# A change to a kernel

A Trainium2 kernel in Tile. Each change is traced through the code before it is run; then its result is given, and at the end why.

## The inputs

From the reference program:

~~~python
D_MODEL = 1024
BATCH = 1
SEQ = 512
DEPTH = 2
N_MIXERS = 4
HEAD_DIM = 64
ROPE_THETA = 500000.0
ROT_DIM = HEAD_DIM // 4
Q_BLOCK = 128
A_HEADS = 16
A_KV_HEADS = 4
A_WINDOW = 128
B_HEADS = 16
B_Q_RANK = 384
B_KV_RANK = 256
B_NOPE = 64
B_ROPE = 32
B_V = 64
C_HEADS = 16
C_KV_HEADS = 4
C_CMP_LEN = 32
C_CMP_STRIDE = 16
C_CMP_HIDDEN = 128
C_SEL_LEN = 64
C_N_SEL = 16
C_WINDOW = 512
D_HEADS = 8
D_SUB = 64
M_GROUPS = 4
M_PER_GROUP = 8
M_EXPERTS = M_GROUPS * M_PER_GROUP
M_TOPK = 2
M_HIDDEN = 512
LN_EPS = 1e-5
RMS_EPS = 1e-6
D_MIX = D_MODEL
N_GROUPS = 4
GROUP_WIDTH = D_MIX // N_GROUPS
N_HEADS_GROUP = GROUP_WIDTH // HEAD_DIM
CONF_KERNEL = 31
SHORT_KERNEL = 3
FFN_KERNEL = 3
D_FF = 2816
BLOCK_Q = 128
RET_CHUNK = 128
ROPE_BASE = 10000.0
NORM_EPS = 1e-6
N_IN_SLICES = 12
D_IN = N_IN_SLICES * GROUP_WIDTH
_drawn_inputs = setup_inputs
def setup_inputs(seed=0):
    out = dict(first_inputs(seed))
    for name, value in second_inputs(seed + 1).items():
        if name != "x":
            out[name + "_2"] = value
    return out
def setup_inputs(seed=0):
    import zlib
    import numpy as np
    out = dict(_drawn_inputs(seed))
    spreads = {}
    factors = {'b_q_norm': 7.01, 'b_kv_norm': 3.987, 'conf_dw_b_2': 2.848, 'conf_ln_b_2': 5.999}
    for name, (base, spread) in spreads.items():
        noise = np.random.default_rng([zlib.crc32(name.encode()), seed]).standard_normal(out[name].shape)
        drawn = base * np.exp(spread * noise) if base else spread * noise
        out[name] = jnp.asarray(drawn.astype(out[name].dtype))
    for name, factor in factors.items():
        out[name] = (out[name] * factor).astype(out[name].dtype)
    return out
~~~

## The kernel

This version passes the check below. Parts that the changes do not touch are left out, as marked.

~~~python
import math
from contextlib import ExitStack
import numpy as np
import concourse.bass as bass
import concourse.tile as tile
from concourse import mybir
from concourse.bass import ds
F32 = mybir.dt.float32
F32R = mybir.dt.float32r
BF16 = mybir.dt.bfloat16
I32 = mybir.dt.int32
U32 = mybir.dt.uint32
# ... lines 13 to 15 left out
PSUM = bass.MemoryType.PSUM
T = 512
D = 1024
NT = 4
# ... lines 20 to 34 left out
SB_PLAN = (0, 0, ("s", 6), (2, 0), 0, 1, (2, 2), 1, (3, 3), 1, (1, 2), 0, (2, 3), 0, (1, 3), 1, (2, 3), 1, (4, 3))
def host_constants():
    c = {}
    f = np.float32
    pos = np.arange(T, dtype=f)
    def rope_table(inv):
        ang = (pos[:, None] * inv[None, :].astype(f)).astype(f).astype(np.float64)
        cos, sin = np.cos(ang).astype(f), np.sin(ang).astype(f)
        t = np.stack([np.concatenate([cos, cos], 1), np.concatenate([-sin, sin], 1)], 1)
        n = t.shape[2]
        return np.ascontiguousarray(t.reshape(NT, 128, 2, n).transpose(1, 0, 2, 3).reshape(128, NT * 2 * n))
    def inv_rope(rot):
        half = rot // 2
        return (f(1.0) / np.power(f(500000.0), np.arange(half, dtype=f) * f(2.0 / rot), dtype=f)).astype(f)
    c["t_rope_a"] = rope_table(inv_rope(16))
    c["t_rope_b"] = rope_table(inv_rope(32))
    c["t_rot"] = rope_table(np.power(f(10000.0), -np.arange(0, 64, 2, dtype=f) / f(64), dtype=f))
    i = np.arange(128)
    prev = np.where(i[None, :] > i[:, None], 0.0, -BIG).astype(f)
    tri = np.where(i[None, :] <= i[:, None], 0.0, -BIG).astype(f)
    stri = np.where(i[None, :] < i[:, None], 0.0, -BIG).astype(f)
    c["t_ident"] = np.eye(128, dtype=f)
    c["t_mask_a"] = np.concatenate([prev, tri], 1)
    c["t_mask_b"] = np.concatenate([np.zeros((128, 384), f), tri], 1)
    c["t_mask_s"] = np.concatenate([np.zeros((128, 384), f), stri], 1)
    c["t_upper"] = (i[:, None] < i[None, :]).astype(f)
    c["t_ones"] = np.ones((128, 128), f)
    c["t_iota"] = np.broadcast_to(np.arange(1, CAP + 1, dtype=f), (128, CAP)).copy()
    c["t_desc"] = np.broadcast_to(np.arange(8, 0, -1, dtype=f), (128, 8)).copy()
    c["t_blk"] = (i[:, None] // 64 == i[None, :] // 64).astype(f) / f(64)
    blk2 = np.zeros((128, 2), f)
    blk2[:64, 0] = 1.0 / 64
    blk2[64:, 1] = 1.0 / 64
    c["t_blk2"] = blk2
    x = np.arange(T)[None, :] - i[:, None]
    dec = []
    for h in range(4):
        lg = math.log1p(-2.0 ** (-5.0 - h))
        dec.append(np.where(x >= 0, np.exp(np.maximum(x, 0) * lg) * 0.125, 0.0))
    c["t_decay"] = np.stack(dec).astype(f)
    return c
class XT:
    def __init__(self, b, n):
        self.tiles = []
        self.grow(b, n)
    def grow(self, b, n):
        for i in range(0, n, 2):
            if n - i >= 2:
                self.tiles.append((b.bt([128, 2, T], F32R, "xh"), b.bt([128, 2, T], F32R, "xl")))
            else:
                t = b.bt([128, 2, T], F32R, "xhl")
                self.tiles.append((t[:, 0:1], t[:, 1:2]))
    def pair(self, k):
        return self.tiles[k // 2]
    def __getitem__(self, k):
        h, l = self.tiles[k // 2]
        return h[:, k % 2], l[:, k % 2]
class Build:
    def __init__(self, tc, I, out, ctx):
        self.tc, self.nc, self.I, self.out = tc, tc.nc, I, out
        nc = self.nc
        pool = lambda n, **k: ctx.enter_context(tc.tile_pool(name=n, bufs=1, **k))
        self.cst = pool("cst")
        self.bigp = pool("bigp")
        self.wtp = pool("wtp")
        self.smp = pool("smp")
        self.rt = pool("rt")
        self.psp = pool("psp", space=PSUM)
        ctx.enter_context(tc.manual_schedule())
        self.live = self.stream = self.n = 0
        self.queue, self.ready, self.taken = [], [], []
        self.prep_as = PREP["a"]
        self.h = [self.cst.tile([128, D], F32, name=f"h{c}") for c in range(NT)]
        self.mhalf = self.cst.tile([128, 1], F32, name="mhalf")
        self.junk = self.cst.tile([128, 512], BF16, name="junk")
        nc.vector.memset(self.mhalf, -0.5)
        self.tq, self.pre_q, self.deferred = [], iter(()), []
        self.bg = iter(())
    def late_consts(self):
        for n, w in (("ones", 128), ("iota", CAP), ("desc", 8), ("upper", 128), ("blk", 128), ("blk2", 2)):
# ... lines 115 to 120 stand in the diff
        return t
    def nm(self, p):
        self.n += 1
        return f"{p}{self.n}"
    def bt(self, shape, dt=F32, name="b"):
        self.live += 1
        assert self.live <= NB, "big slots"
        return self.bigp.tile(shape, dt, name=self.nm(name), tag="big", bufs=NB)
    def free(self, n=1):
        self.live -= n
        assert self.live >= 0
        self.pump()
    def wt(self, shape, dt=F32, name="w"):
        return self.wtp.tile(shape, dt, name=self.nm(name), tag="wt", bufs=NWT)
    def sm(self, cols, name="s"):
        if cols <= 16:
            return self.smp.tile([128, cols], F32, name=self.nm(name), tag="sm", bufs=32)
        return self.smp.tile([128, cols], F32, name=self.nm(name), tag="sml", bufs=5)
    def ps(self, shape, name="p", dt=F32):
        return self.psp.tile(shape, dt, name=self.nm(name), tag="ps", bufs=8)
    def push(self, specs, cap):
        self.queue.extend((sp, cap) for sp in specs)
        self.pump()
    def recap(self, cap):
        self.queue = [(sp, cap) for sp, _ in self.queue]
        self.pump()
    def pump(self):
        while self.queue:
            (parts, shape, split), cap = self.queue[0]
            cost = 2 if split else 1
            if self.live + cost + split > NB or self.stream + cost > cap:
                return
            self.queue.pop(0)
            self.live += cost
            self.stream += cost
            st = self.bigp.tile(shape, F32, name=self.nm("st"), tag="big", bufs=NB)
            for dst, src in parts:
                self.nc.sync.dma_start(dst(st), src)
            self.ready.append([st, split, cost, 0])
    def split(self, e, eng=None):
        nc = self.nc
        assert self.live < NB, "big slots"
        st, _, _, _ = e
        shape = list(st.shape)
        hi = self.bigp.tile(shape, F32R, name=self.nm("hi"), tag="big", bufs=NB)
        lo = self.bigp.tile(shape, F32R, name=self.nm("lo"), tag="big", bufs=NB)
        nc.scalar.activation(hi, st, AF.Copy)
        (eng or nc.gpsimd).tensor_tensor(out=lo, in0=st, in1=hi.bitcast(F32), op=ALU.subtract)
        e[0], e[1] = (hi, lo), False
    def part(self, name):
        self.prep_as = PREP[name]
        self.recap(self.prep_as[3])
    def prep(self, n=None, age=None, look=None):
        d = self.prep_as
        n, age, look = (d[i] if x is None else x for i, x in enumerate((n, age, look)))
        for e in self.ready[:look]:
            if n and e[1] and e[3] >= age:
                self.split(e)
                n -= 1
            e[3] += 1
    def take(self):
        assert self.ready, (self.live, self.stream)
        if self.ready[0][1]:
            self.split(self.ready[0], self.nc.vector)
        t, _, cost, _ = self.ready.pop(0)
        self.taken.append(cost)
        return t
    def done(self):
        n = sum(self.taken)
        self.taken = []
        self.stream -= n
        self.free(n)
    def spec(self, ap, k0, nk, c0, n):
        src = ap[k0 * 128:(k0 + nk) * 128, c0:c0 + n].rearrange("(k p) c -> p k c", p=128)
        return ([(lambda t: t, src)], [128, nk, n], True)
    def spec_tm(self, ap, c0, n=512, ks=None):
        ks = list(range(ap.shape[0] // 128)) if ks is None else ks
        return [self.spec(ap, ks[i], min(2, len(ks) - i), c0, n) for i in range(0, len(ks), 2)]
    def mm3(self, p, ah, al, bh, bl, first, last):
        nc = self.nc
# ... lines 201 to 203 left out
    def tm_block(self, xT, order, consume, n=512, lag=None, late=False, hooks={}):
# ... lines 205 to 208 left out
        for t in range(NT):
            s = slice(t * 128, (t + 1) * 128)
# ... lines 211 to 213 left out
            for i, k in enumerate(order):
# ... lines 215 to 229 left out
    def tm_block_k(self, xT, order, consume, n=512, pre=None):
        pp = [self.ps([128, 512])[:, :n] for _ in range(NT)]
        for i, k in enumerate(order):
            if i % 2 == 0:
                hi, lo = self.take()
            for t in range(NT):
                if pre and i == 0:
                    pre(t)
                s = slice(t * 128, (t + 1) * 128)
# ... lines 239 to 260 left out
    def rstd(self, var, eps, out=None):
        nc = self.nc
        n = var.shape[1]
        r = self.sm(n)
# ... lines 265 to 277 left out
    def ln_chunk(self, c, gb, between=None, st=None):
        nc = self.nc
        h = self.h[c]
        if st is None:
            st = self.sm(12)
            self.ln_half(c, 0, st)
        self.ln_half(c, 1, st)
        mv = self.sm(2)
# ... lines 286 to 290 left out
        for s in (slice(0, 512), slice(512, 1024)):
            nc.vector.scalar_tensor_tensor(h[:, s], h[:, s], r, gb[1][:, s], op0=ALU.mult, op1=ALU.add)
    def rstd2(self, ss, eps):
        nc = self.nc
        r = self.sm(1)
# ... lines 296 to 299 left out
    def ln_parts(self, c, gb, su):
        nc = self.nc
        h = [self.h[c][:, q * 512:(q + 1) * 512] for q in range(2)]
        nm, v = self.sm(1), self.sm(2)
        nc.vector.tensor_scalar(nm, su[:, 0:1], su[:, 1:2], -1.0 / D, op0=ALU.add, op1=ALU.mult)
        for q in range(2):
            nc.scalar.activation(self.junk, h[q], AF.Square, bias=nm, accum_out=v[:, q:q + 1])
# ... lines 307 to 309 left out
        for q in range(2):
            nc.vector.scalar_tensor_tensor(x[q], h[q], nm, gb[0][:, q * 512:(q + 1) * 512], op0=ALU.add, op1=ALU.mult)
# ... lines 312 to 315 left out
    def t_chunk(self, srcs, c):
# ... lines 317 to 320 left out
        s = slice(c * 128, (c + 1) * 128)
        for j in range(2):
            p = self.ps([128, 4, 128])
            for k in range(4):
                nc.tensor.transpose(p[:, k], srcs[j][:, k * 128:(k + 1) * 128], self.ident)
# ... lines 326 to 334 left out
    def rope(self, x, tab, nh, half):
        nc = self.nc
        n = nh * half * 2
        tmp = self.sm(n) if n <= 128 else self.wt([128, n], F32, "rp")
        tmp = tmp.rearrange("p (h d) -> p h d", d=2 * half)
        cos = tab[:, 0:1, :].to_broadcast([128, nh, 2 * half])
        s0 = tab[:, 1:2, 0:half].to_broadcast([128, nh, half])
        s1 = tab[:, 1:2, half:2 * half].to_broadcast([128, nh, half])
        nc.vector.tensor_tensor(out=tmp[:, :, 0:half], in0=x[:, :, half:2 * half], in1=s0, op=ALU.mult)
        nc.vector.tensor_tensor(out=tmp[:, :, half:2 * half], in0=x[:, :, 0:half], in1=s1, op=ALU.mult)
        nc.vector.tensor_tensor(out=x, in0=x, in1=cos, op=ALU.mult)
        nc.vector.tensor_tensor(out=x, in0=x, in1=tmp, op=ALU.add)
    def step(self, n=1):
        for _ in range(n):
            next(self.bg, None)
    def weave(self, *gens):
        gens = list(gens)
        while gens:
            for g in list(gens):
                try:
                    next(g)
                except StopIteration:
                    gens.remove(g)
    def specs_a(self):
# ... lines 359 to 362 left out
        for half in range(2):
            for gp in range(2):
                v = wo[gp * 512:(gp + 1) * 512, half * 512:(half + 1) * 512].rearrange("(q f d) c -> q d f c", q=2, f=4)
# ... lines 366 to 368 left out
    def layer_a(self):
        nc, I = self.nc, self.I
        s, o = self.specs_a()
        x = I["x"][0]
        self.ident = self.const("t_ident", [128, 128])
# ... lines 374 to 378 left out
        rt = self.sm(128)
        nc.sync.dma_start(rt, I["t_rope_a"])
        rt = rt.rearrange("p (a b c) -> p a b c", a=NT, b=2)
# ... lines 382 to 384 left out
        sink = self.sm(16)
# ... lines 386 to 390 left out
        def eat(dst, nh):
            def f(t, p):
                d = dst[t // 2][:, t % 2]
                nc.scalar.copy(d, p)
                self.rope(d[:, :nh * 64].rearrange("p (h d) -> p h d", d=64)[:, :, 0:16], rt[:, t], nh, 8)
# ... lines 396 to 408 left out
        next(q0)
# ... lines 410 to 417 left out
        def tr_q(q):
            qTs = [self.bt([128, 2, T], F32, "qT") for _ in range(2)]
            qT.extend(qTs[j // 2][:, j % 2] for j in range(4))
            for j in range(4):
                p = self.ps([128, T])
                for t in range(NT):
                    nc.tensor.transpose(p[:, t * 128:(t + 1) * 128], qq[q][t // 2][:, t % 2, j * 128:(j + 1) * 128], self.ident)
                (nc.vector.tensor_copy if j % 2 else nc.scalar.copy)(qT[4 * q + j], p)
        def tr_k(g):
            p = self.ps([128, T])
            for t in range(NT):
                nc.tensor.transpose(p[:, t * 128:(t + 1) * 128], kd[t // 2][:, t % 2, g].rearrange("p a d -> p (a d)"), self.ident)
            (nc.vector.tensor_copy if g % 2 else nc.scalar.copy)(kT[g], p)
        next(q0)
        next(q0)
# ... lines 433 to 437 left out
        next(q1)
# ... lines 439 to 445 left out
        def S_(u, mid=None):
# ... lines 447 to 450 left out
            bs = slice(b * 128, (b + 1) * 128)
            mx, nm, es, sums = self.sm(8), self.sm(8), self.sm(8), self.sm(8)
            hs = slice(8 * q, 8 * q + 8)
            P[u] = {}
            for g in range(2):
                pe = [self.ps([128, 2, 256]) for _ in range(2)]
                for m in range(2):
                    for i in range(2):
                        r = slice(i * 64, (i + 1) * 64)
# ... lines 460 to 469 left out
            nc.vector.scalar_tensor_tensor(nm, mx, scale, sink[:, hs], op0=ALU.mult, op1=ALU.max)
            nc.vector.tensor_tensor(out=es, in0=sink[:, hs], in1=nm, op=ALU.subtract)
            nc.vector.tensor_scalar(nm, nm, -1.0, None, op0=ALU.mult)
            st[u] = nm, es, sums
        def E_(u, i):
            nm, es, sums = st[u]
            for h in range(4 * i, 4 * i + 4):
                x = P[u][h]
                nc.scalar.activation(x, x, AF.Exp, bias=nm[:, h:h + 1], scale=scale, accum_out=sums[:, h:h + 1])
            if i:
                nc.scalar.activation(es, es, AF.Exp)
        def N_(u):
            nm, es, sums = st.pop(u)
# ... lines 483 to 492 left out
        def PT_(u):
            PT[u] = []
            nkb = width(u) // 128
            for gi in range(2):
                for kb in range(nkb):
                    pt = self.ps([128, 4, 128])
                    for hh in range(4):
                        nc.tensor.transpose(pt[:, hh], P[u][4 * gi + hh][:, kb * 128:(kb + 1) * 128], self.ident)
                    y = self.wt([128, 4, 128], F32, "PT")
                    (nc.vector.tensor_copy if kb else nc.scalar.copy)(y, pt)
# ... lines 503 to 516 left out
        def O_(u):
            q, b = u // 4, u % 4
            po = out.pop(u)
            bs = slice(b * 128, (b + 1) * 128)
            self.split_to(*((*(x[:, :, bs] for x in oT.pair(4 * q + k)), po[:, k:k + 2]) for k in (0, 2)))
        S_(0)
        E_(0, 0)
        E_(0, 1)
        next(q1)
        N_(0)
        S_(1)
        E_(1, 0)
        def attend():
            for u in range(8):
                if u == 2:
                    tr_q(1)
                    oT.grow(self, 4)
                    gb.extend([self.brow(I["ln_g"][0, 0]), self.brow(I["ln_b"][0, 0])])
                PT_(u)
                if u < 7:
                    E_(u + 1, 1)
                if u < 6:
                    S_(u + 2, lambda: N_(u + 1))
                elif u == 6:
                    N_(7)
                if u:
                    O_(u - 1)
                if u == 0:
                    next(q1)
                if u == 1:
                    for _ in q1:
                        pass
                    self.free(8)
                    self.part("a")
                yield
                PV_(u)
                if u < 6:
                    E_(u + 2, 0)
            O_(7)
            yield
        self.proj_ln(oT, gb, attend(), {6: 1, 7: 1}, 12)
        self.free(8)
    def proj_ln(self, oT, gb, side, at, nfree):
        nc = self.nc
        st = [self.sm(12) for _ in range(NT)]
        def eat(half):
            def f(t, p):
                hc = self.h[t][:, half * 512:(half + 1) * 512]
                nc.vector.scalar_tensor_tensor(hc, hc, ALPHA, p, op0=ALU.mult, op1=ALU.add)
                if half:
                    self.ln_chunk(t, gb, st=st[t])
                    self.after(t)
                else:
                    self.ln_half(t, 0, st[t])
            return f
        k8 = list(range(8))
        main = self.tm_block_k(oT, k8, eat(0))
        for i, _ in enumerate(side):
            for _ in range(at.get(i, 0)):
                next(main)
        for _ in main:
            pass
        self.free(nfree)
        self.recap(NB)
        for _ in self.tm_block(oT, k8, eat(1), hooks=self.hooks):
            pass
        self.free(2)
    def specs_moe(self, l):
        g, u, d = self.I["moe_w_gate"][l], self.I["moe_w_up"][l], self.I["moe_w_down"][l]
        s = []
        for p in range(NE // 2):
            for w in (g, u):
                for k in (0, 2, 4, 6):
                    for e in (2 * p, 2 * p + 1):
                        s.append(([(lambda t: t, w[e].rearrange("(p k) c -> p k c", k=8)[:, k:k + 2])], [128, 2, 512], False))
            for k in range(4):
                for e in (2 * p, 2 * p + 1):
                    s.append(([(lambda t: t, d[e].rearrange("(p k) c -> p k c", k=4)[:, k:k + 1])], [128, 1, 1024], False))
        return s
    def moe_begin(self, l):
# ... lines 597 to 603 stand in the diff
        self.rg = {n: t(n, w) for n, w in (("gl", 4), ("gy", 4), ("es", 8), ("m8", 8), ("ee", 16), ("top", 2), ("sel", 32), ("R", 32))}
        self.R = self.rg["R"]
        self.st0 = {"P": self.wt([128, NT, 2 * CAP], F32R, "P"), "px": [self.ps([128, 64, 8]) for _ in range(2)]}
        self.xr, self.pl = {}, {}
    def moe_x(self, c):
        nc = self.nc
        xs = self.xr[c] = []
        for j in range(2):
            p = self.ps([128, 4, 128])
            for k in range(4):
                d0 = (4 * j + k) * 128
                nc.tensor.transpose(p[:, k], self.h[c][:, d0:d0 + 128], self.ident)
            x = self.wt([128, 4, 128], F32, "xr")
            nc.scalar.copy(x, p)
            xs.append(x)
# ... lines 619 to 627 stand in the diff
        el = pl[:, 4:36].rearrange("p (g e) -> p g e", e=8)
        gm, gf = (g["top"][:, c, i:i + 1] for i in range(2))
        gy, es, m8, ee, sel = (g[n][:, c] for n in ("gy", "es", "m8", "ee", "sel"))
        ge = [128, 4, 8]
        nc.vector.tensor_reduce(gm, pl[:, 0:4], axis=AX, op=ALU.max)
        yield
        nc.vector.scalar_tensor_tensor(gy, pl[:, 0:4], gm, self.desc[:, 0:4], op0=ALU.is_equal, op1=ALU.mult)
        yield
        nc.vector.tensor_reduce(gf, gy, axis=AX, op=ALU.max)
        yield
        gyb = gy[:, :, None].to_broadcast(ge)
        t32 = self.rtile([128, 4, 8])
        nc.vector.scalar_tensor_tensor(t32, gyb, gf, el, op0=ALU.is_equal, op1=ALU.mult)
        yield
        nc.scalar.copy(g["gl"][:, c], pl[:, 0:4])
        nc.vector.tensor_reduce(es, t32.rearrange("p g e -> p e g"), axis=AX, op=ALU.add)
        yield
        nc.vector.max(m8, es)
        yield
        ix = self.rt.tile([128, 8], U32, name=self.nm("ix"), tag="ix", bufs=4)
        nc.vector.max_index(ix, m8, es)
        yield
        sh = [128, 2, 8]
        ee = ee.rearrange("p (i e) -> p i e", i=2)
        nc.vector.scalar_tensor_tensor(ee, ix[:, 0:2, None].to_broadcast(sh), 1.0, self.iota[:, None, 0:8].to_broadcast(sh),
                                       op0=ALU.add, op1=ALU.is_equal)
        yield
        e12 = self.sm(8)
        nc.vector.tensor_tensor(out=e12, in0=ee[:, 0], in1=ee[:, 1], op=ALU.add)
        yield
        nc.vector.scalar_tensor_tensor(sel.rearrange("p (g e) -> p g e", e=8), gyb, gf, e12[:, None, :].to_broadcast(ge),
                                       op0=ALU.is_equal, op1=ALU.mult)
        yield
    def moe_rank(self, c):
        nc, sel = self.nc, self.rg["sel"]
        pr = self.ps([128, 2, 32])
        for d in range(c):
            nc.tensor.matmul(pr, self.ones, sel[:, d:d + 1].to_broadcast([128, 2, 32]), start=(d == 0), stop=False)
        yield
        nc.tensor.matmul(pr, self.upper, sel[:, c:c + 2], start=(c == 0), stop=False)
        nc.tensor.matmul(pr[:, 1], self.ones, sel[:, c], start=False, stop=True)
        yield
        yield
        nc.vector.scalar_tensor_tensor(self.R[:, c:c + 2], pr, 1.0, sel[:, c:c + 2], op0=ALU.add, op1=ALU.mult)
        yield
        sh = [128, 2, 2, CAP]
        nc.vector.tensor_tensor(out=self.st0["P"][:, c:c + 2].rearrange("p c (e j) -> p c e j", e=2),
                                in0=self.R[:, c:c + 2, 0:2, None].to_broadcast(sh),
                                in1=self.iota[:, None, None, :].to_broadcast(sh), op=ALU.is_equal)
        yield
    def moe_parts(self, c):
        nc = self.nc
        nc.scalar.activation(self.hh[c], self.h[c], AF.Copy)
        nc.gpsimd.tensor_tensor(out=self.hl[c], in0=self.h[c], in1=self.hh[c].bitcast(F32), op=ALU.subtract)
    def rtile(self, shape):
        n = int(np.prod(shape[1:]))
        t = self.rt.tile([128, n], F32, name=self.nm("r"), tag="rs" if n <= 32 else "rb", bufs=5 if n <= 32 else 1)
        if len(shape) == 3:
            return t.rearrange("p (a b) -> p a b", a=shape[1])
        return t.rearrange("p (a b c) -> p a b c", a=shape[1], b=shape[2])
    def moe_weights(self):
        nc, g = self.nc, self.rg
        g4, e8, ge = [128, NT, 4], [128, NT, 8], [128, NT, 4, 8]
        col = lambda i: g["top"][:, :, i]
        bc = lambda x, sh: x[:, :, None].to_broadcast(sh)
        gl, gy, m8 = g["gl"], g["gy"], g["m8"]
        e1, e2 = g["ee"][:, :, 0:8], g["ee"][:, :, 8:16]
        nc.vector.tensor_tensor(out=gl, in0=gl, in1=bc(col(0), g4), op=ALU.subtract)
        nc.scalar.activation(gl, gl, AF.Exp)
        r = self.sm(NT)
        nc.vector.tensor_tensor(out=r, in0=m8[:, :, 1], in1=m8[:, :, 0], op=ALU.subtract)
        nc.scalar.activation(r, r, AF.Exp)
        nc.vector.tensor_tensor(out=gy, in0=gy, in1=bc(col(1), g4), op=ALU.is_equal)
        gs = self.sm(NT)
        nc.vector.tensor_reduce(gs, gl, axis=AX, op=ALU.add)
        nc.vector.reciprocal(gs, gs)
        w1 = self.sm(NT)
        nc.vector.tensor_scalar(w1, r, 1.0, None, op0=ALU.add)
        nc.vector.reciprocal(w1, w1)
        nc.vector.tensor_tensor(out=w1, in0=w1, in1=gs, op=ALU.mult)
# ... lines 708 to 714 left out
        Wt = self.rt.tile([128, NT, 32, 3], BF16, name=self.nm("Wt"), tag="Wt")
# ... lines 716 to 730 left out
    def moe_pick(self, st, c, j):
        for n, src in enumerate((self.hh, self.hl)):
            self.nc.tensor.matmul(st["px"][j], st["P"][:, c], src[c][:, j * 512:(j + 1) * 512],
                                  start=(c == 0 and n == 0), stop=(c == NT - 1 and n == 1))
    def moe_xg(self, st, j):
# ... lines 736 to 738 left out
        for kh in range(2):
            o, i = st["xg"][kh][:, :, j * 64:(j + 1) * 64], st["px"][j][:, :, kh * 4:(kh + 1) * 4].rearrange("s p k -> s k p")
            (nc.vector.tensor_copy if j else nc.scalar.copy)(o, i)
# ... lines 742 to 748 left out
    def moe_back(self, st):
# ... lines 750 to 753 left out
            nc.tensor.matmul(pw, P16[:, c], st["W"][:, c], start=(c == 0), stop=(c == NT - 1))
        ws = self.sm(1)
        for e in range(2):
            r = slice(e * 64, (e + 1) * 64)
            nc.vector.tensor_reduce(ws[r], pw[r, e], axis=AX, op=ALU.add)
        pc = self.ps([128, NT, 128], dt=BF16)
        for c in range(NT):
            nc.tensor.transpose(pc[:, c], P16[:, c], self.ident16)
        C = self.wt([128, NT, 128], F32R, "C")
        nc.scalar.copy(C, pc)
        st.update(ws=ws, C=C)
    def moe_xT(self, st):
        nc = self.nc
        st["xT"] = []
        for kh in range(2):
            p = self.ps([128, 4, 128])
            for k in range(4):
                nc.tensor.transpose(p[:, k], st["xg"][kh][:, k], self.ident)
            x = self.wt([128, 4, 128], F32, "xT")
            (nc.vector.tensor_copy if kh else nc.scalar.copy)(x, p)
            st["xT"].append(x)
    def moe_in(self, st, take):
        nc = self.nc
        p = self.ps([128, 512])
        for k in range(0, 8, 2):
            we = [take(), take()]
            for kk in (k, k + 1):
                for e in range(2):
                    r = slice(e * 64, (e + 1) * 64)
                    nc.tensor.matmul(p[r], st["xT"][kk // 4][:, kk % 4, r], we[e][:, kk - k], start=(kk == 0), stop=(kk == 7))
            self.done()
        return p
    def moe_gate(self, st, take):
        p = self.moe_in(st, take)
        st["sg"] = self.wt([128, 512], F32, "sg")
        self.nc.scalar.activation(st["sg"], p, AF.Silu)
    def moe_up(self, st, take):
        p = self.moe_in(st, take)
        hid = st["hid"] = self.wt([128, 4, 128], F32, "hid")
        self.nc.vector.tensor_tensor(out=hid.rearrange("s k p -> s p k"), in0=st["sg"].rearrange("s (p k) -> s p k", k=4),
                                     in1=p.rearrange("s (p k) -> s p k", k=4), op=ALU.mult)
    def moe_hT(self, st):
        nc = self.nc
        p = self.ps([128, 4, 128])
        for k in range(4):
            nc.tensor.transpose(p[:, k], st["hid"][:, k], self.ident)
        st["hT"] = self.wt([128, 4, 128], F32, "hT")
        nc.scalar.copy(st["hT"], p)
    def moe_down(self, st, take):
        nc = self.nc
        pd = [self.ps([128, 512]) for _ in range(2)]
        for k in range(4):
            we = [take(), take()]
            for j in range(2):
                for e in range(2):
                    r = slice(e * 64, (e + 1) * 64)
                    nc.tensor.matmul(pd[j][r], st["hT"][:, k, r], we[e][:, 0, j * 512:(j + 1) * 512], start=(k == 0), stop=(k == 3))
            self.done()
        st["y"] = []
        for j in range(2):
            yh, yl = self.wt([128, 512], F32R, "yh"), self.wt([128, 512], F32R, "yl")
            nc.scalar.activation(yh, pd[j], AF.Copy, scale=st["ws"])
            nc.vector.scalar_tensor_tensor(yl, pd[j], st["ws"], yh.bitcast(F32), op0=ALU.mult, op1=ALU.subtract)
            st["y"].append((yh, yl))
    def moe_combine(self, st, first, last=None):
        nc = self.nc
        for i in range(8):
            j, c = (i % 2, i // 2) if last else (i // 4, i % 4)
            yh, yl = st["y"][j]
            py = self.ps([128, 512])
            nc.tensor.matmul(py, st["C"][:, c], yh, start=True, stop=False)
            nc.tensor.matmul(py, st["C"][:, c], yl, start=False, stop=True)
            hc = self.h[c][:, j * 512:(j + 1) * 512]
            if not last:
                nc.vector.scalar_tensor_tensor(hc, hc, ALPHA if first else 1.0, py, op0=ALU.mult, op1=ALU.add)
                continue
            if not j:
                su = self.sm(2)
            nc.vector.scalar_tensor_tensor(hc, hc, 1.0, py, op0=ALU.mult, op1=ALU.add, accum_out=su[:, j:j + 1])
            if j:
# ... lines 834 to 847 stand in the diff
            self.ready.insert(16 + c, [t, False, 0, 0])
        self.weave(self.moe_route(0), self.moe_route(1))
        r2 = self.moe_rank(2)
        self.weave(self.moe_rank(0), self.moe_route(2), self.moe_route(3))
        next(r2)
        for j in range(2):
            self.moe_pick(st, 0, j)
            self.moe_pick(st, 1, j)
        self.weave(r2)
        for j in range(2):
            self.moe_pick(st, 2, j)
            self.moe_pick(st, 3, j)
            self.moe_xg(st, j)
        self.moe_xT(st)
        self.moe_p16(st)
        self.moe_weights()
    def moe_main(self, l, before, last):
        nc = self.nc
        np_ = NE // 2
        self.moe_start()
        sts = [{"R": self.R[:, :, 2 * p:2 * p + 2], "W": self.Wt[:, :, 2 * p:2 * p + 2]} for p in range(np_)]
        sts[0].update(self.st0)
        for p, st in enumerate(sts):
            if p == 2:
                self.moe_combine(sts[p - 1], False)
                if OVERFLOW:
                    self.moe_overflow(l)
                self.recap(28)
            nx = sts[p + 1] if p + 1 < np_ else None
            if nx:
                self.moe_onehot(nx)
            else:
                self.free(8)
                before()
            self.moe_gate(st, self.take)
            if p == 0:
                self.moe_back(st)
                self.moe_most()
            if p and p != 2:
                self.moe_combine(sts[p - 1], p == 1)
            self.moe_up(st, self.take)
            if nx:
                self.moe_gather(nx)
            self.moe_hT(st)
            if nx:
                self.moe_xT(nx)
            if p == 1:
                self.recap(24)
            self.moe_down(st, self.take)
            if p == 0:
                for c in range(NT):
                    nc.gpsimd.tensor_tensor(out=self.h[c], in0=self.hh[c].bitcast(F32), in1=self.hl[c].bitcast(F32), op=ALU.add)
        self.moe_combine(sts[-1], False, last)
    def moe_most(self):
        nc = self.nc
        m = self.sm(1)
        nc.vector.tensor_reduce(m, self.R.rearrange("p c e -> p (c e)"), axis=AX, op=ALU.max)
        p = self.ps([128, 128])
        nc.tensor.transpose(p[:1], m, self.ident)
        self.most = self.rt.tile([1, 1], I32, name=self.nm("mi"), tag="mi")
        nc.vector.tensor_reduce(self.most, p[:1], axis=AX, op=ALU.max)
    def moe_overflow(self, l):
        nc, tc, I = self.nc, self.tc, self.I
        x = self.bigp.tile([128, 1024], F32, name=self.nm("Rx"), tag="big", bufs=NB)
        R = x[:, 0:128].rearrange("p (c e) -> p c e", c=NT)
        Wt, wx = (x[:, i:i + 192].bitcast(BF16).rearrange("p (c e k) -> p c e k", c=NT, k=3) for i in (128, 320))
        most = nc.values_load(self.most[0:1, 0:1], min_val=0, max_val=T)
        with tc.If(most > CAP):
            nc.vector.tensor_copy(R, self.R)
            nc.vector.tensor_copy(Wt, self.Wt)
            with tc.For_i(0, (T - 1) // CAP, 1):
                nc.vector.tensor_scalar(R, R, float(-CAP), None, op0=ALU.add)
                with tc.For_i(0, NE // 2, 1) as p:
                    def dyn():
                        for w in (I["moe_w_gate"][l], I["moe_w_up"][l]):
                            v = w.rearrange("(a two) (p k) c -> a two p k c", two=2, k=8)
                            for k in (0, 2, 4, 6):
                                for e in range(2):
                                    yield v[ds(p, 1), e, :, k:k + 2], [128, 2, 512]
                        v = I["moe_w_down"][l].rearrange("(a two) (p k) c -> a two p k c", two=2, k=4)
# ... lines 928 to 931 left out
                    dy = [self.bigp.tile([128, 1024], F32, name=self.nm("dy"), tag="big", bufs=NB) for _ in range(2)]
                    def take():
                        src, shape = next(it)
# ... lines 935 to 955 left out
        I = self.I
# ... lines 957 to 967 left out
    def start_b(self):
        nc, I = self.nc, self.I
        rt = self.wt([128, NT, 2, 32], F32, "rt")
        nc.sync.dma_start(rt.rearrange("p a b c -> p (a b c)"), I["t_rope_b"])
# ... lines 972 to 981 left out
        def down(t):
            self.flush(t)
            s = slice(t * 128, (t + 1) * 128)
# ... lines 985 to 987 left out
            ss = self.sm(4)
            pp = [self.ps([128, 512]), self.ps([128, 512])[:, :160]]
            for b in (1, 0) if t else (0, 1):
# ... lines 991 to 995 left out
                if b:
                    nc.scalar.copy(c1[:, :128], pp[1][:, :128])
                    nc.vector.tensor_copy(c1[:, 192:224], pp[1][:, 128:160])
                    nc.scalar.activation(jk[:, 0:128], pp[1][:, 0:128], AF.Square, accum_out=ss[:, 2:3])
                    self.rope(c1[:, 192:224].rearrange("p (h d) -> p h d", h=1), rt[:, t], 1, 16)
# ... lines 1001 to 1011 left out
            def rest():
                nc.tensor.transpose(pkr[:96, s], c1[:, 128:224], self.ident)
                p, p2 = self.ps([128, 4, 128]), self.ps([128, 4, 128])
                for f in range(3):
                    nc.tensor.transpose(p[:, f], c0[:, f * 128:(f + 1) * 128], self.ident)
                nc.tensor.transpose(p2[:, 0], c0[:, 384:512], self.ident)
                nc.tensor.transpose(p2[:, 1], c1[:, 0:128], self.ident)
# ... lines 1019 to 1030 left out
        self.b0 = rt, cq, ckv, pkr, rest[3]
    def layer_b(self):
        nc, I = self.nc, self.I
        for _ in self.down:
            pass
        rt, cq, ckv, pkr, rest3 = self.b0
# ... lines 1037 to 1041 left out
        def q_step(g, t, ws):
# ... lines 1043 to 1045 left out
            s = slice(t * 128, (t + 1) * 128)
# ... lines 1047 to 1054 left out
            nc.scalar.copy(d.rearrange("p j (x d) -> p j x d", d=64)[:, :, 0:3:2],
# ... lines 1056 to 1058 left out
            tmp = self.sm(128).rearrange("p (j e d) -> p j e d", j=2, e=2)
            tab = rt[:, t]
# ... lines 1061 to 1076 left out
        def v_step(g, t, ws):
# ... lines 1078 to 1080 left out
            s = slice(t * 128, (t + 1) * 128)
# ... lines 1082 to 1088 left out
            (nc.scalar.copy if t % 2 else nc.vector.tensor_copy)(V[g][:, t].rearrange("p h d -> p (h d)"), p)
# ... lines 1090 to 1108 left out
        def T_(u):
            qT[u] = []
            for i in range(2):
                m = 96 + 32 * i
                p = self.ps([128, T])
                for t in range(NT):
                    nc.tensor.transpose(p[:m, t * 128:(t + 1) * 128], Q[u // 2][t // 2][:, t % 2, u % 2, 64 * i:64 * i + m], self.ident)
# ... lines 1116 to 1123 left out
        def S_(u):
# ... lines 1125 to 1127 left out
            mx, rs = self.sm(8), self.sm(8)
# ... lines 1129 to 1169 left out
        next(fl), next(fl)
        rest3()
        for i in range(2):
            nc.scalar.copy(ring[1][:64, i], pkr[:64])
            nc.vector.tensor_copy(ring[0][64:96, i], pkr[64:96])
        for _ in range(8):
            next(fl)
# ... lines 1177 to 1181 left out
        for _ in range(4):
            next(fl)
        N_(0, st[1])
        oT = XT(self, 0)
        def attend():
            for u in range(8):
# ... lines 1188 to 1194 left out
                for i in range(5):
                    next(fl, None)
# ... lines 1197 to 1208 left out
        I = self.I
# ... lines 1210 to 1221 left out
    def columns(self, n, blocks, tag):
# ... lines 1223 to 1225 left out
        for m in range(blocks):
            nc.tensor.transpose(p[:, m], raw[:n, m], self.ident[:n, :n])
        t = self.rt.tile([128, blocks, n], F32, name=self.nm("cp"), tag=tag)
# ... lines 1229 to 1241 left out
    def pre_start(self, c):
        nc = self.nc
        x = [self.wt([128, 512], F32, "xn") for _ in range(2)]
        ss = self.sm(2)
# ... lines 1246 to 1257 left out
    def pre_finish(self, n=2):
        for _ in range(n):
            next(self.pre_q, None)
# ... lines 1261 to 1266 left out
    def post_norm(self, g, src, c, ss, sg):
# ... lines 1268 to 1274 left out
        for s, y in ((slice(0, 512), sg), (slice(512, 1024), x)):
# ... lines 1276 to 1278 left out
    def fm_split(self, n, consume):
        ws = [self.take() for _ in range(n)]
        pp = [self.ps([128, T]) for _ in range(n)]
        for s in (slice(0, 256), slice(256, 512)):
            self.flush(1 if s.start == 0 else 3)
            xT = self.xT
            for i, ((hi, lo), p) in enumerate(zip(ws, pp)):
# ... lines 1286 to 1295 left out
    def rope_to(self, dst, src, tab, nh, half):
        nc = self.nc
        n = nh * half * 2
        tmp = self.wt([128, n], F32, "rp").rearrange("p (h d) -> p h d", d=2 * half)
        nc.vector.tensor_tensor(out=tmp[:, :, 0:half], in0=src[:, :, half:2 * half], in1=tab[:, 1:2, 0:half].to_broadcast([128, nh, half]), op=ALU.mult)
        nc.vector.tensor_tensor(out=tmp[:, :, half:2 * half], in0=src[:, :, 0:half], in1=tab[:, 1:2, half:2 * half].to_broadcast([128, nh, half]), op=ALU.mult)
        nc.vector.tensor_tensor(out=dst, in0=src, in1=tab[:, 0:1, :].to_broadcast([128, nh, 2 * half]), op=ALU.mult)
        nc.gpsimd.tensor_tensor(out=dst, in0=dst, in1=tmp, op=ALU.add)
    def mix(self, l):
        nc, I = self.nc, self.I
# ... lines 1306 to 1313 left out
        mT.tiles = [None] * 4
# ... lines 1315 to 1345 left out
        def sb(j):
# ... lines 1347 to 1350 left out
            for b in (3, 2, 0, 1):
                for i in range(2):
                    r = slice(i * 64, (i + 1) * 64)
# ... lines 1354 to 1394 left out
        def eat_v(v):
            return lambda t, p: nc.scalar.copy(v[:, t], p)
# ... lines 1397 to 1404 left out
        S = [sb(0), sb(1)]
# ... lines 1406 to 1418 left out
        def units(n, taps):
            for _ in range(n):
                next(blk, None)
                self.step(taps)
        for op in SB_PLAN:
            if op in (0, 1):
                next(S[op])
# ... lines 1426 to 1437 left out
        def tr_r(j):
            for b in range(2):
                p = self.ps([128, T])
                for t in range(NT):
                    nc.tensor.transpose(p[:, t * 128:(t + 1) * 128], rqt[b][:, t, j * 128:(j + 1) * 128], self.ident)
                (nc.vector.tensor_copy if b else nc.scalar.copy)(rqk[j][:, b], p)
        var = self.ps([128, NT, 2, 2])
        oc = []
        def ret(j):
# ... lines 1447 to 1449 left out
            for b in range(NT):
                n = (NT - b) * 128
                for i in range(2):
                    r = slice(i * 64, (i + 1) * 64)
# ... lines 1454 to 1464 left out
            nc.scalar.copy(o, po)
# ... lines 1466 to 1477 left out
        def ret_end():
            vs_ = self.sm(16)
# ... lines 1480 to 1482 left out
            for j in range(2):
                p = self.ps([128, T])
                for t in range(NT):
                    for i in range(2):
                        nc.tensor.matmul(p[i * 64:(i + 1) * 64, t * 128:(t + 1) * 128], rs[:, t, j, i:i + 1].to_broadcast([128, 64]),
                                         self.ident, start=True, stop=True)
# ... lines 1489 to 1493 left out
        def sc_c(p):
            c = self.wt([128, T], F32, "c")
            nc.scalar.copy(c, p)
# ... lines 1497 to 1515 left out
        def conf():
# ... lines 1517 to 1531 left out
            v4 = self.sm(NT)
# ... lines 1533 to 1536 left out
            for t in range(NT):
                nc.tensor.matmul(p[:, t * 128:(t + 1) * 128], rs[:, t:t + 1].to_broadcast([128, 128]), self.ident, start=True, stop=True)
# ... lines 1539 to 1547 left out
        next(R[0])
        self.free(2)
        self.fm(xT, sc_c)
        next(R[0])
        self.fm(xT, sc_h)
        next(R[0])
        next(R[1])
        self.fm(xT, sc_h)
        next(R[0])
        next(R[1])
        self.fm(xT, r_g)
        next(R[1])
        c = conf()
        next(c)
        self.fm(xT, r_g)
        next(R[1])
        e = ret_end()
        next(e)
        next(c)
        self.fm(xT, sc_b(0))
        next(c)
        next(e)
        self.fm(xT, sc_b(1))
        next(e)
# ... lines 1572 to 1576 left out
    def out_norm(self, xT, order, g, parts=None):
# ... lines 1578 to 1581 left out
        def add(half, t, p):
            if parts is None:
                return p
            x = parts[half][t // 2][:, t % 2]
            nc.vector.tensor_tensor(out=x, in0=x, in1=p, op=ALU.add)
            return x
        def eat0(t, p):
            sss.append(self.sm(3))
# ... lines 1590 to 1606 left out
    def transpose_causal(self, P):
        nc = self.nc
        PT = [[None] * 4, [None] * 4]
        both = None
        for i in range(2):
            for kbs in ((0,), (1, 3), (2,)):
# ... lines 1613 to 1616 left out
                for kb in kbs:
                    n = (NT - kb) * 128
                    for b in range(kb, NT):
                        nc.tensor.transpose(p[:, o + (b - kb) * 128:o + (b - kb + 1) * 128], P[i][b][:, kb * 128:(kb + 1) * 128], self.ident)
# ... lines 1621 to 1625 left out
                (nc.scalar.copy if (kbs[0] + i) % 2 else nc.vector.tensor_copy)(x[:, :o], p[:, :o])
# ... lines 1627 to 1634 left out
        I = self.I
# ... lines 1636 to 1641 left out
    def ffn(self, l):
        nc, I = self.nc, self.I
# ... lines 1644 to 1669 left out
        def put(half):
            def g(t, p):
                nc.scalar.copy(f[half][t // 2][:, t % 2], p)
            return g
        for half in range(2):
            for _ in self.tm_block_k(aT, list(range(FP)), put(half)):
# ... lines 1676 to 1686 left out
    def run(self):
        nc, I = self.nc, self.I
        def to_moe(l):
            def f(c):
# ... lines 1691 to 1695 left out
                if c > 1:
                    self.moe_parts(c - 2)
# ... lines 1698 to 1703 left out
        for l in range(2):
# ... lines 1705 to 1725 left out
            def last(c, su):
                A = lambda: next(lns[c])
                M = lambda k: next(lns[k])
# ... lines 1729 to 1732 left out
                def B(k):
                    next(lns[k])
# ... lines 1735 to 1740 left out
                def X(k):
                    next(self.pq[k], None)
# ... lines 1743 to 1767 left out
                else:
                    B(2)
                    self.prep(2, age=0, look=6)
                    next(self.down)
# ... lines 1772 to 1815 left out
~~~

## The check

Each version is built for the chip and then run in the instruction-level simulator with its race detector on. The run must end, and the outputs must be finite and agree with the reference within bounds. A version can fail by a data race, a semaphore race, a deadlock, NaN or inf, wrong values, a read of memory that it has not written, or a refusal by the build. The simulator fills memory that was never written with NaN and refuses most reads of bytes that still belong to an earlier tile. Tile gives a tile its slot at its first write; tiles of one tag take their slots in the order in which the code first writes them, while other ready work may be reordered; a deadlock over slots is found when the kernel is built.

## Change 1, to the kernel above

~~~diff
--- before.py
+++ after.py
@@ -115,6 +115,8 @@
             setattr(self, n, self.const("t_" + n, [128, w]))
         self.ident16 = self.cst.tile([128, 128], BF16, name="ident16")
         self.nc.vector.tensor_copy(self.ident16, self.ident)
+        self.fold = self.cst.tile([128, 36], F32, name="fold")
+        self.nc.vector.tensor_tensor(out=self.fold, in0=self.ident[:, 0:36], in1=self.ident[:, 64:100], op=ALU.add)
     def const(self, name, shape):
         t = self.cst.tile(shape, F32, name=name)
         self.nc.sync.dma_start(t, self.I[name])
@@ -597,7 +599,8 @@
         nc, I = self.nc, self.I
         self.hh = [self.bt([128, D], F32R, "hh") for _ in range(NT)]
         self.hl = [self.bt([128, D], F32R, "hl") for _ in range(NT)]
-        self.wr = self.rt.tile([128, 8, 36], F32, name=self.nm("wr"), tag="wr")
+        self.wr = self.wt([128, 8, 64], F32, "wr")
+        nc.gpsimd.memset(self.wr[:, :, 36:64], 0.0)
         nc.sync.dma_start(self.wr[:, :, 0:4], I["moe_w_group"][l].rearrange("(k p) c -> p k c", p=128))
         nc.sync.dma_start(self.wr[:, :, 4:36], I["moe_w_expert"][l].rearrange("(k p) c -> p k c", p=128))
         t = lambda n, *sh: self.rt.tile([128, NT, *sh], F32, name=self.nm(n), tag=n)
@@ -619,9 +622,15 @@
     def moe_logits(self, c):
         nc = self.nc
         xs = self.xr.pop(c)
+        p = self.ps([128, 128])
+        for k in range(8):
+            nc.tensor.matmul(p[64 * (k % 2):64 * (k % 2) + 64], self.wr[:, k], xs[k // 4][:, k % 4], start=(k < 2), stop=(k > 5))
+        yield
+        lt = self.sm(128)
+        nc.scalar.copy(lt, p)
         pl = self.pl[c] = self.ps([128, 36])
-        for k in range(8):
-            nc.tensor.matmul(pl, xs[k // 4][:, k % 4], self.wr[:, k], start=(k == 0), stop=(k == 7))
+        nc.tensor.matmul(pl, lt, self.fold, start=True, stop=True)
+        yield
     def moe_route(self, c):
         nc, g = self.nc, self.rg
         pl = self.pl.pop(c)
@@ -834,14 +843,21 @@
                 last(c, su)
     def moe_start(self):
         nc, st = self.nc, self.st0
+        L = [self.moe_logits(c) for c in range(NT)]
         self.moe_x(0)
+        self.moe_x(1)
+        next(L[0])
+        self.moe_x(2)
+        next(L[0])
+        next(L[1])
         self.moe_parts(2)
-        for c in range(NT):
-            if c < 3:
-                self.moe_x(c + 1)
-            if c == 1:
-                self.moe_parts(3)
-            self.moe_logits(c)
+        next(L[1])
+        next(L[2])
+        self.moe_x(3)
+        next(L[2])
+        next(L[3])
+        next(L[3])
+        self.moe_parts(3)
         for c, (parts, shape, _) in enumerate(self.hs):
             t = self.h[c].rearrange("p (k c) -> p k c", k=shape[1])
             nc.sync.dma_start(t, parts[0][1])
~~~

### Trace

1. The hunks, in order.
 - `late_consts`: new constant tile `fold` [128, 36], written by one VectorE add of two column slices of `ident`.
 - `moe_begin`: `wr` leaves pool `rt` (tag "wr", 8×36) for tag "wt" (8×64), with a GpSimd memset of columns 36:64.
 - `moe_logits`: becomes a generator. Eight matmuls go into `p` [128, 128] in two partition halves. Then come a ScalarE copy to `lt` (tag "sml") and one matmul with `fold` into `pl` [128, 36].
 - `moe_start`: the loop becomes a hand-written interleave of `moe_x`, `next(L[c])` and `moe_parts`.

2. `fold`: is it legal, and is it the right matrix? `in0=self.ident[:, 0:36]` is one at row j, column j. `in1=self.ident[:, 64:100]` is one at row 64+j, column j. For j=0 the rows are 0 and 64; for j=17, 17 and 81; for j=35, 35 and 99. Both slices lie inside 128 columns. Both SBUF inputs start at partition 0, so the quadrant hazard for two SBUF inputs in the Trainium skill's "VectorE: DVE Perf Modes" does not arise. `ident` is written in `layer_a` by `self.const("t_ident", [128, 128])`, and the line just above already reads it for `ident16`. The call of `late_consts` is in left-out lines. The same call produces `iota`, `desc`, `ones` and `upper`, which routing and ranking need, so `fold` exists by the same point. Tile adds the waits.

3. `wr`: does every byte read have a writer? A matmul takes `self.wr[:, k]`, columns 0 to 63 of row k. The DMAs write 0:4 and 4:36 for all eight k, and the memset writes 36:64 for all eight. 4+32+28=64, with no gap or overlap. GpSimd writes SBUF here, not PSUM. The tile is 8·64·4 = 2048 bytes, the same as `xr` at 4·128·4, so the slot of tag "wt" does not grow. `rt` loses 1152 bytes and `cst` gains 160, so space needs no sum.

4. Can the longer-lived slot of tag "wt" lock up? `wr` holds its slot from the memset in `moe_begin` to the last matmul of `L[3]`. `P` is requested in `moe_begin` too, but its first write is in `moe_rank`, after all four logits, so it does not hold a slot beside `wr`. In `moe_start` the live "wt" tiles are `wr` and the `xr` pairs: after `moe_x(1)`, 1+4. `moe_x(2)` comes after the first `next(L[0])`, which is the last reader of pair 0, so 1+4 again. `moe_x(3)` follows the first step of `L[2]`, leaving only `wr` and the new pair, 1+2. The old loop also held two pairs. NWT, and the "wt" tiles that the left-out lines hold between `moe_begin` and `moe_start`, are not printed; nothing printed shows the tag full there. This remains the largest unverified quantity.

5. First matmul set, run by hand. k=0: `p[0:64]`, start true, stop false. k=1: `p[64:128]`, start true. k=2 and 3: both flags false. k=6 and 7: stop true for each half. The stationary operand is [128, 64], the moving one [128, 128], and the output [64, 128] has matching shape. Could the start at k=1 clear the bits of the half opened at k=0? The halves cover quadrants 0–1 and 2–3. The Trainium skill's "PSUM — Partial Sum Buffer" states that a first matmul clears one bank over only the quadrants it writes, and that groups in different quadrants are independent. The even chain therefore survives. 128 fp32 columns are 512 bytes, within one bank. Row tiles are equal because K is 128 for both halves, so the collision between row tiles does not apply either.

6. Second stage: is the arithmetic the old logits? `p[e, t]` holds the sum over even k for expert column e, and `p[64+e, t]` the sum over odd k. `lt` copies all 128 partitions, all written. `matmul(pl, lt, fold)` yields token t, column j: lt[j, t] + lt[64+j, t]. That is the full sum over k for j below 36. Rows 36–63 and 100–127 are exact zeros from the memset and meet zero weights in `fold`, so no NaN enters. Operands are F32 throughout, as in the old logits; only the rounding order changes. Column order, groups 0:4 and experts 4:36, matches `pl[:, 4:36]` in `moe_route`.

7. `lt` in tag "sml": `sm(128)` gives [128, 128], 512 bytes, the size already used by `rt = self.sm(128)`. Five buffers exist, and each `lt` ends at its own `pl` matmul. Sharing with earlier `rope` temporaries is ordered by releases.

8. Generator schedule: does each stage run, and after its data? `xs = self.xr.pop(c)` executes at the first `next`. The order is x0, x1, L0a, x2, L0b, L1a, parts 2, L1b, L2a, x3, L2b, L3a, L3b, parts 3. L2a follows x2 and L3a follows x3. Each generator gets exactly two steps; the trailing yield prevents a StopIteration on the second. All `self.pl[c]` are set before `self.weave(self.moe_route(0), ...)`.

9. PSUM count at eight slots: at x2, L0's `p` is live with two transposes whose copies are issued at once. At L3b the live tiles are pl0 to pl2, L3's `p`, and pl3: five. `px` is first written in `moe_pick`, later. All releases are issued before the writes that need them, so no cycle appears in the printed order.

10. Moving `moe_parts(3)` to the end: the loop with `nc.sync.dma_start(t, parts[0][1])` overwrites `h[c]`, and still comes after every `moe_x` and `moe_parts`. Tile tracks these reads before the writes. Outside `moe_parts(3)` itself, `hh[3]` and `hl[3]` are first read in `moe_pick(st, 3, j)`, which comes afterwards.

11. Weighing: no certain fault emerged. The riskiest new access is the pair of accumulation groups in one bank, closed by the `64 * (k % 2)` slice placing them in separate quadrants. The residual risk is a slot deadlock from `wr` in tag "wt", where NWT is unseen. The forecast is a pass.

Verdict before the run: it passes the check (chance of passing: 82 in 100).

### Result

The version passed the check.

## Why change 1 passed

A near version failed with a data race:

~~~text
PsumBankConflict: PSUM bank conflict (core 0): PE WRITE(p382_1846) and the earlier PE WRITE(p382_1846) both use PSUM bank 5, partitions 0-31, and nothing orders them: the earlier instruction is PE instruction #797 and engine PE is only synchronized with PE instructions through #796. PSUM collision: two Tensor Engine matmuls from different row tiles (stationary operands at SBUF partitions 0 and 64, tiling mode 64x128) write the same PSUM bank quadrant (partitions 0-127 and 0-127) without ordering. The PE array runs different row tiles of one tiling mode concurrently; on trn2 this is NRT error 1004 (PSUM_COLLISION) at 4 or more fp32 columns per matmul and silently wrong sums at 1-2 columns.
[cut]
~~~

From that version to this one:

~~~diff
--- before.py
+++ after.py
@@ -116,4 +116,6 @@
         self.ident16 = self.cst.tile([128, 128], BF16, name="ident16")
         self.nc.vector.tensor_copy(self.ident16, self.ident)
+        self.fold = self.cst.tile([128, 36], F32, name="fold")
+        self.nc.vector.tensor_tensor(out=self.fold, in0=self.ident[:, 0:36], in1=self.ident[:, 64:100], op=ALU.add)
     def const(self, name, shape):
         t = self.cst.tile(shape, F32, name=name)
@@ -598,5 +600,6 @@
         self.hh = [self.bt([128, D], F32R, "hh") for _ in range(NT)]
         self.hl = [self.bt([128, D], F32R, "hl") for _ in range(NT)]
-        self.wr = self.rt.tile([128, 8, 36], F32, name=self.nm("wr"), tag="wr")
+        self.wr = self.wt([128, 8, 64], F32, "wr")
+        nc.gpsimd.memset(self.wr[:, :, 36:64], 0.0)
         nc.sync.dma_start(self.wr[:, :, 0:4], I["moe_w_group"][l].rearrange("(k p) c -> p k c", p=128))
         nc.sync.dma_start(self.wr[:, :, 4:36], I["moe_w_expert"][l].rearrange("(k p) c -> p k c", p=128))
@@ -621,14 +624,11 @@
         xs = self.xr.pop(c)
         p = self.ps([128, 128])
-        half = [slice(64 * i, 64 * i + 36) for i in range(2)]
         for k in range(8):
-            nc.tensor.matmul(p[half[k % 2]], self.wr[:, k], xs[k // 4][:, k % 4], start=(k < 2), stop=(k > 5))
+            nc.tensor.matmul(p[64 * (k % 2):64 * (k % 2) + 64], self.wr[:, k], xs[k // 4][:, k % 4], start=(k < 2), stop=(k > 5))
         yield
         lt = self.sm(128)
-        for r in half:
-            nc.scalar.copy(lt[r], p[r])
+        nc.scalar.copy(lt, p)
         pl = self.pl[c] = self.ps([128, 36])
-        for i, r in enumerate(half):
-            nc.tensor.matmul(pl, lt[r], self.ident[r, r], start=(i == 0), stop=(i == 1))
+        nc.tensor.matmul(pl, lt, self.fold, start=True, stop=True)
         yield
     def moe_route(self, c):
~~~

The place most easily broken is the return from two 64-partition halves to one logits tile. `p` holds even k on partitions 0–63 and odd k on 64–127, and the two must be summed across partitions. Here `lt` is copied whole and one matmul, `nc.tensor.matmul(pl, lt, self.fold, start=True, stop=True)`, contracts all 128 partitions, so one full-height operand writes `pl`.

The near version summed with two matmuls into the same `pl`, from `lt[r]` with `r` starting at 0 and at 64. The message names that pair: row tiles at SBUF partitions 0 and 64, mode 64x128, one bank, partitions 0-127, nothing ordering them. The rule comes from the message and from the Trainium skill's PSUM page: different row tiles of one tiling mode may not write one bank × quadrant at once.

The whole copy and full contraction need every row of `p` finite. `wr` widened to 64 columns with `nc.gpsimd.memset(self.wr[:, :, 36:64], 0.0)` gives that, and `fold` has zero rows at 36–63 and 100–127. The first stage's halves differ by column tile, with all 128 contraction rows, so they write disjoint quadrants.

On a chip. No chip run of this version is shown, and a pass in the simulator leaves that open.

The trace in hindsight. The forecast was right. Step 5 closed the halves of `p`; step 6 gave the single `fold` matmul, without naming the row-tile collision that it avoids.

Step 4's "The old loop also held two pairs" is true, though the old peak had no `wr` beside the pairs, and its numbers recount correctly. Step 4 does end `wr` too late: its last reader is the eighth matmul of L3's first step, while the last matmul of `L[3]` reads `lt` and `fold`. Step 9's "five" is one too many: `nc.scalar.copy(lt, p)` is the last reader of L3's `p`, and the `pl` matmul needs `lt`, so at most four tiles of the logits are needed at once there. Both slips overstate the slots held, so the forecast did not suffer.

Steps 2 and 4 rested on left-out lines: the call of `late_consts`, and NWT with its other holders. The pass settles both for this build: no slot deadlock, and `fold` written before its read.

To carry over. When partial sums on different partition ranges are combined by matmul, check the start partitions of the stationary operands: two row tiles of one tiling mode that write one PSUM bank and quadrant without ordering collide, one full-height contraction does not, provided every contracted row is written.
